# A change to a kernel

A Trainium2 kernel in raw Bass. Each change is traced through the code before it is run; then its result is given, and at the end why.

## The inputs

From the reference program:

~~~python
D_MODEL = 1024
BATCH = 1
SEQ = 256
DEPTH = 2
CHUNK = 64
HEAD_DIM = 64
N_SELF_HEADS = 12
N_DIFF_HEADS = 6
N_MEM_HEADS = 4
N_MEM = 256
SELF_WIDTH = N_SELF_HEADS * HEAD_DIM
MEM_WIDTH = N_MEM_HEADS * HEAD_DIM
IN_WIDTH = 3 * SELF_WIDTH + MEM_WIDTH
LEFT_CHUNKS = 8
BAND = (LEFT_CHUNKS + 1) * CHUNK
REL_CLIP = 128
N_REL = 2 * REL_CLIP + 1
Q_BLOCK = 128
D_FF = 2816
ROPE_THETA = 10000.0
EPS = 1e-6
NEG_INF = -1e30
N_MIXERS = 2
N_A_LAYERS = (DEPTH + 1) // 2
N_B_LAYERS = DEPTH // 2
DEPTH_2 = 1
N_MIXERS_2 = 3
N_LAYERS_A = len(range(0, DEPTH_2, N_MIXERS_2))
N_LAYERS_B = len(range(1, DEPTH_2, N_MIXERS_2))
N_LAYERS_C = len(range(2, DEPTH_2, N_MIXERS_2))
DEEPNORM_ALPHA = (2.0 * DEPTH_2) ** 0.25
DEEPNORM_BETA = (8.0 * DEPTH_2) ** -0.25
LN_EPS = 1e-5
A_HEADS = 8
A_HEAD_DIM = D_MODEL // A_HEADS
MOBA_BLOCK = 256
MOBA_TOPK = 3
MOBA_Q_CHUNK = 16
REL_BUCKETS = 32
REL_MAX_DIST = 128
B_GROUPS = 8
B_WIDTH = 2 * D_MODEL
B_CHUNK = 128
C_HEADS = 4
C_CHUNK = 64
def setup_inputs(seed=0):
    out = dict(first_inputs(seed))
    for name, value in second_inputs(seed + 1).items():
        if name != "x":
            out[name + "_2"] = value
    return out
def setup_inputs(seed=0):
    import zlib
    import numpy as np
    out = dict(_drawn_inputs(seed))
    spreads = {}
    factors = {'mem_norm': 6.696,
     'mem_q_norm': 8.0,
     'mem_k_norm': 8.0,
     'a_q_norm': 4.641,
     'a_k_norm': 6.18,
     'b_q_norm': 2.953,
     'b_k_norm': 2.827,
     'b_lambda_k1': 2.8,
     'b_lambda_k2': 2.752,
     'b_subln': 3.146,
     'moe_b_router_2': 2.833,
     'moe_b_gate_up_2': 8.0,
     'moe_b_down_2': 8.0}
    for name, (base, spread) in spreads.items():
        noise = np.random.default_rng([zlib.crc32(name.encode()), seed]).standard_normal(out[name].shape)
        drawn = base * np.exp(spread * noise) if base else spread * noise
        out[name] = __import__('jax').numpy.asarray(drawn.astype(out[name].dtype))
    for name, factor in factors.items():
        out[name] = (out[name] * factor).astype(out[name].dtype)
    return out
~~~

## The kernel

This version passes the check below. Parts that the changes do not touch are left out, as marked.

~~~python
from contextlib import ExitStack
import math
import numpy as np
import concourse.bass as bass
from concourse import mybir
F32 = mybir.dt.float32
F32R = mybir.dt.float32r
BF16 = mybir.dt.bfloat16
I32 = mybir.dt.int32
ALU = mybir.AluOpType
ACT = mybir.ActivationFunctionType
AX = mybir.AxisListType
P = 128
D = 1024
KT = D // P
TB = 2
S = TB * P
HD = 64
D_FF = 2816
SELF_W = 768
IN_W = 2560
IN_ORDER = (4, 0, 1, 2, 3)
N_E = 32
TOP_K = 4
NEG = -1e30
EPS = 1e-6
LN_EPS = 1e-5
ALPHA = 2.0 ** 0.25
LAMBDA_INIT = 0.8 - 0.6 * math.exp(-0.3)
LIMIT = 7.0
SWIGLU_ALPHA = 1.702
TRIG_STEPS = 20
BIG = 3e38
MOE_LOADS = 16 * 7
MASK_W = 4 * 128 + 64 + 32 + 34
PI_BELOW = 3.1415925
CH = 2048
RAW = 6
CUT = 3
AHEAD = 2
MOE_CUT, MOE_AHEAD = 4, 3
LAP = 6
FFN_PAIRS = D_FF // 256
FFN_C = 3 * FFN_PAIRS
KV_C, IN_C, OUT_C = 2, 10, 4
LAYER_C = 2 * FFN_C + KV_C + IN_C + OUT_C
MOBA_IN_C = 12
MOE_C0 = 2 * LAYER_C + MOBA_IN_C + OUT_C
EXPERT_C = 12
SLOTS = 64
ROUNDS = S // SLOTS
EV = ROUNDS * N_E + 2
REL_W = 256
def is_key(kind, tile):
    return tile >= 8 if kind == "moba" else 6 <= tile < 12 or tile >= 14
def n_diff(groups, n):
    return sum(g["diff"] for g in groups[:n + 1])
def build(nc, a, out):
    with ExitStack() as ctx:
        sem = lambda name: ctx.enter_context(nc.semaphore(name))
        def sb(name, shape, dt=F32, stack=ctx):
            return stack.enter_context(nc.sbuf_tensor("sb_" + name, shape, dt))
# ... lines 63 to 117 left out
        att.close()
        moe, routing = ExitStack(), ExitStack()
        xn_hi = sb("xn_hi", [P, TB, D], F32R, moe)
        xn_lo = sb("xn_lo", [P, TB, D], F32R, moe)
        pick = sb("pick", [P, 2, TB, P], F32R, moe)
        pickT = sb("pickT", [P, S], F32R, moe)
        slot_gate = sb("slot_gate", [P, 2], stack=moe)
        sel = sb("sel", [96, 2, P], BF16, moe)
        gate = sb("gate", [P, TB, EV], stack=moe)
        place = sb("place", [P, TB, EV], stack=moe)
        more_lo = ExitStack()
        w_lo3 = sb("w_lo3", [P, CH], F32R, more_lo)
        more_lo.close()
        ln = sb("ln", [P, 2, 2, D], stack=moe)
        crowd_i = sb("crowd_i", [P, 2], I32, moe)
        masks = sb("masks", [P, MASK_W], stack=moe)
        iota_row, before, ones = masks[:, 0:P], masks[:, P:2 * P], masks[:, 2 * P:3 * P]
        first_slots, fold = masks[:, 3 * P:4 * P], masks[:, 4 * P:4 * P + SLOTS]
        fold_logits = masks[0:2 * N_E, 4 * P + SLOTS:4 * P + SLOTS + N_E]
        onehot96 = masks[0:96, MASK_W - 34:MASK_W]
        wr2 = sb("wr2", [P, KT, 2, N_E], F32R, routing)
        wr = sb("wr", [P, KT, N_E], stack=routing)
        lgT = sb("lgT", [2 * N_E, S], stack=routing)
        lg = sb("lg", [P, TB, N_E], stack=routing)
        lg_row = sb("lg_row", [P, N_E], stack=routing)
        top8 = sb("top8", [P, TB, 8], stack=routing)
        needles = sb("needles", [P, TB, 8], stack=routing)
        rest = sb("rest", [P, TB, N_E], stack=routing)
        share = sb("share", [P, TB, N_E], stack=routing)
        counted = sb("counted", [P, TB, N_E], stack=routing)
        share_sum = sb("share_sum", [P, TB], stack=routing)
        chosen = sb("chosen", [P, TB, N_E], stack=routing)
        crowd = sb("crowd", [P, N_E + 4], stack=routing)
        routing.close()
        h_rows = sb("h_rows", [P, 2, 2, 512], stack=moe)
        m_g = sb("m_g", [P, 256], stack=moe)
        m_sig = sb("m_sig", [P, 256], stack=moe)
        m_u = sb("m_u", [P, 256], stack=moe)
        m_gu = sb("m_gu", [P, 256], stack=moe)
        m_act = sb("m_act", [P, 2, 256], stack=moe)
        moe.close()
        turned_rows.close()
        def cut_slot(c):
            s = c % (CUT if c < MOE_C0 else MOE_CUT)
            return (w_hi[:, s, :], w_lo[:, s, :]) if s < CUT else (w_hi3[:], w_lo3[:])
        ps = ctx.enter_context(nc.psum_tensor("ps", [P, 8, 512], F32))
        qk_flat = qkT[:].rearrange("p a b -> p (a b)")
        rel_rows = probT[:].rearrange("p a b c -> p (a b c)")
        mem = prob[:].rearrange("p a b c -> p (a b c)").rearrange("p (b d) -> p b d", b=TB)
        ext = nc.dram_tensor("ext", (3, 12, 512), F32)
        raw_loaded = [sem(f"raw_loaded{i}") for i in range(RAW)]
        hi_made, lo_made, chunk_used = sem("hi_made"), sem("lo_made"), sem("chunk_used")
        x_loaded, ident_loaded, rows_loaded = sem("x_loaded"), sem("ident_loaded"), sem("rows_loaded")
        small_loaded = sem("small_loaded")
        up_limited = sem("up_limited")
        flip_loaded = sem("flip_loaded")
        bias_loaded, bias_step, bias_made = sem("bias_loaded"), sem("bias_step"), sem("bias_made")
        gcol_turned, qscale_made = sem("gcol_turned"), sem("qscale_made")
        squared, ms_made, std_made, rstd_made, normed = (sem("squared"), sem("ms_made"), sem("std_made"),
# ... lines 177 to 188 left out
        qk_turned, q_copied, k_copied = sem("qk_turned"), sem("q_copied"), sem("k_copied")
        scored, max_made, prob_made, total_read, mixed, probT_turned, probT_made, pv_done, o_made = (
            sem("scored"), sem("max_made"), sem("prob_made"), sem("total_read"),
            sem("mixed"), sem("probT_turned"), sem("probT_made"), sem("pv_done"), sem("o_made"))
        sub_step, sub_ms, sub_std, sub_normed = sem("sub_step"), sem("sub_ms"), sem("sub_std"), sem("sub_normed")
        lam_step, lam_exp, trig_step, trig_sin, trig_gains = (sem("lam_step"), sem("lam_exp"), sem("trig_step"),
                                                              sem("trig_sin"), sem("trig_gains"))
        ln_step, ln_var, ln_std, ln_rows = sem("ln_step"), sem("ln_var"), sem("ln_std"), sem("ln_rows")
        moe_loaded, wr_cut, wr_ready, logits_done, logits_copied, logits_folded = (
            sem("moe_loaded"), sem("wr_cut"), sem("wr_ready"), sem("logits_done"), sem("logits_copied"),
            sem("logits_folded"))
        route_step, chosen_made, shifted, route_exp, crowd_done, crowd_made = (
            sem("route_step"), sem("chosen_made"), sem("shifted"), sem("route_exp"), sem("crowd_done"),
            sem("crowd_made"))
        xn_hi_made, xn_lo_made = sem("xn_hi_made"), sem("xn_lo_made")
        m_zero = sem("m_zero")
        picked, gathered, xs_hi_made, xs_lo_made = (sem("picked"), sem("gathered"), sem("xs_hi_made"),
                                                    sem("xs_lo_made"))
        limited, m_sig_made, m_gu_made, m_act_made = (sem("limited"), sem("m_sig_made"), sem("m_gu_made"),
                                                      sem("m_act_made"))
        h_read = sem("h_read")
        folded, m_hi_made, m_lo_made, pickT_turned, pickT_made, gate_made = (
            sem("folded"), sem("m_hi_made"), sem("m_lo_made"), sem("pickT_turned"), sem("pickT_made"),
            sem("gate_made"))
        y_hi_made, y_lo_made, scattered, last_scattered = (
            sem("y_hi_made"), sem("y_lo_made"), sem("scattered"), sem("last_scattered"))
        out_stored = sem("out_stored")
        block = ctx.enter_context(nc.Block())
        c_ffn1 = lambda i: i * LAYER_C
        c_kv = lambda i: i * LAYER_C + FFN_C
        c_in = lambda i: c_kv(i) + KV_C
        c_out = lambda i: c_in(i) + IN_C
        c_ffn2 = lambda i: c_out(i) + OUT_C
        c_moba = 2 * LAYER_C
        c_moba_out = c_moba + MOBA_IN_C
        round_laps = lambda r: (N_E * EXPERT_C // LAP) * r
        g_kv, g_in, g_out = (lambda i: 8 * i), (lambda i: 8 * i + 1), (lambda i: 8 * i + 6)
        g_moba, g_moba_out = 16, 22
# ... lines 227 to 252 left out
        def head_sums(n):
            return 24 if n == 1 else 8 * IN_ORDER[n - 1]
        def pr_width(kind):
            return 3 * D if kind == "moba" else IN_W
        def pr_view(kind):
            w = pr_width(kind)
            return pr[:, 0:TB * w].rearrange("p (b w) -> p b w", b=TB)
        def row_by_distance(heads):
            return rel_rows[0:heads, 512:1024]
        @block.sync
        def _(sp):
            def load_chunk(c, src, laps=0, shape=None):
                if c >= RAW or not isinstance(laps, int):
                    sp.wait_ge(lo_made, LAP * laps + (c - RAW + 1))
                dst = raw[:, c % RAW, :].rearrange("p (a n) -> p a n", a=shape)
                sp.dma_start(dst, src).then_inc(raw_loaded[c % RAW], 16)
# ... lines 269 to 276 left out
                def two_steps(it):
                    for jj in range(2):
                        j = 1 + jj + 2 * it
                        c = c0 + 2 + 3 * jj
                        load_chunk(c, gsrc(wg, j), it, shape=KT)
                        load_chunk(c + 1, gsrc(wu, j), it, shape=KT)
                        load_chunk(c + 2, dsl(j - 1), it, shape=2)
# ... lines 284 to 287 left out
            def product_chunks(c0, w, order):
                for n, col in enumerate(order):
                    for h in range(2):
                        src = w[h * 512:(h + 1) * 512, col * 512:(col + 1) * 512].rearrange("(k p) n -> p k n", p=P)
                        load_chunk(c0 + 2 * n + h, src, shape=4)
            def load_strips(n, heads, used):
                sp.wait_ge(ext_copied, n + 1)
                sp.dma_start(ext[n, 0:heads, :], row_by_distance(heads)).then_inc(ext_stored, 16)
                sp.wait_ge(ext_stored, 16 * (n + 1))
                sp.wait_ge(chunk_used, used)
                for h in range(heads):
                    src = bass.AP(ext, (n * 12 + h) * 512, [[1, P], [1, REL_W]])
                    sp.dma_start(strip[:, h, :], src).then_inc(strip_loaded, 16)
# ... lines 301 to 349 left out
            def expert_chunk(e, n, c, laps):
                if n < 8:
                    col = (n // 4) * 512 + ((n // 2) % 2) * D
                    h = n % 2
                    w = a["moe_w_gate_up_2"][0]
                else:
                    col = ((n - 8) % 2) * 512
                    h = (n - 8) // 2
                    w = a["moe_w_down_2"][0]
                src = w[bass.ds(e, 1), h * 512:(h + 1) * 512, col:col + 512].rearrange("e (k p) n -> p (e k) n", p=P)
                load_chunk(c, src, laps, shape=4)
            def expert_loads(r):
                with sp.Fori(0, N_E // 2 - 1) as it:
                    for n in range(MOE_AHEAD, MOE_AHEAD + 2 * EXPERT_C):
                        expert_chunk(2 * it + n // EXPERT_C, n % EXPERT_C, MOE_C0 + n, round_laps(r) + 4 * it)
                c = MOE_C0 + (N_E - 2) * EXPERT_C
                for n in range(MOE_AHEAD, MOE_AHEAD + 2 * EXPERT_C):
                    expert_chunk((N_E - 2 + n // EXPERT_C) % N_E, n % EXPERT_C, c + n, round_laps(r))
            for n in range(MOE_AHEAD):
                expert_chunk(0, n, MOE_C0 + n, 0)
            expert_loads(0)
            sp.wait_ge(crowd_made, 1)
            more = sp.value_load(crowd_i[0:1, 0:1], min_val=0, max_val=ROUNDS - 1)
            with sp.If(more > 0):
                with sp.Fori(1, more + 1) as r:
                    expert_loads(r)
            for b in range(TB):
                sp.wait_ge(ln_rows, TB + b + 1)
                sp.dma_start(out[0, b * P:(b + 1) * P, :], x[:, b, :]).then_inc(out_stored, 16)
            sp.wait_ge(out_stored, 16 * TB)
        @block.gpsimd
        def _(pool):
            pool.wait_ge(bias_loaded, 16 * 6)
            n = 0
            for t in range(3):
                src = qk_flat[0:96, t * D:(t + 1) * D]
                part = qk_flat[0:96, 3 * D:3 * D + 512].bitcast(BF16)
                for r in range(3):
                    if r:
                        pool.tensor_tensor(src, src, part, ALU.subtract).then_inc(bias_step, 1)
                        n += 1
                        pool.wait_ge(bias_step, n)
                    pool.tensor_copy(part, src).then_inc(bias_step, 1)
                    n += 1
                    pool.wait_ge(bias_step, n)
                    last = pool.tensor_copy(bias_parts[32 * r:32 * r + 32, t * D:(t + 1) * D],
                                            part[32 * r:32 * r + 32, :])
                    if t < 2 or r < 2:
                        last.then_inc(bias_step, 1)
                        n += 1
                        pool.wait_ge(bias_step, n)
            last.then_inc(bias_made, 1)
            pool.wait_ge(flip_loaded, 16)
            pool.wait_ge(bias_made, 1)
            pool.tensor_copy(flip_bf[:], flip[:]).then_inc(mask_made, 1)
            pool.wait_ge(mask_made, 1)
            pool.memset(chunk_mask[:], 0.0).then_inc(mask_made, 1)
            pool.wait_ge(mask_made, 2)
            pool.memset(chunk_mask[64:P, 192:REL_W], NEG).then_inc(mask_made, 1)
            pool.wait_ge(strip_loaded, 16 * 12)
            pool.wait_ge(mask_made, 3)
            pool.memset(strip[64:P, :, 192:REL_W], NEG).then_inc(strip_ready, 1)
        @block.scalar
        def _(sc):
            def cut(c, laps=0):
                sc.wait_ge(raw_loaded[c % RAW], 16 * (c // RAW + 1) + 16 * laps)
                if c >= CUT:
                    sc.wait_ge(chunk_used, c + 1 + LAP * laps - (CUT if c < MOE_C0 + MOE_AHEAD else MOE_CUT))
                sc.activation(cut_slot(c)[0], raw[:, c % RAW, :], ACT.Copy).then_inc(hi_made, 1)
            def warm(func):
                sc.activation(stat[:, 12:13], ident[:, 0:1], func)
            def norm(n, t, src, ready=None):
                warm(ACT.Sqrt)
                if t:
                    sc.wait_ge(turned, 4 * t)
                for b in range(TB):
                    if ready:
                        sc.wait_ge(x_updated, ready + b)
                    sc.activation(nat[:, b, :], src[:, b, :], ACT.Square,
                                  accum_out=stat[:, b:b + 1]).then_inc(squared, 1)
                sc.wait_ge(ms_made, n + 1)
                sc.activation(stat[:, 4:6], stat[:, 2:4], ACT.Sqrt).then_inc(std_made, 1)
            def turn(t, gain=None):
                for q in range(4):
                    sc.wait_ge(turned, 4 * t + q + 1)
                    if gain is None:
                        sc.activation(xT_hi[:, 2 * q:2 * q + 2, :].rearrange("p a b -> p (a b)"), ps[:, q, :],
                                      ACT.Copy).then_inc(turn_hi, 1)
                    else:
                        for k in (2 * q, 2 * q + 1):
                            ins = sc.activation(xT_hi[:, k, :], ps[:, q, (k % 2) * S:(k % 2 + 1) * S],
                                                ACT.Identity, scale=gcol[:, gain + k:gain + k + 1])
                        ins.then_inc(turn_hi, 1)
            def ffn_step(g, c, slot, laps=0):
                sc.wait_ge(chunk_used, c + 1 + LAP * laps)
                sc.activation(sig[:, slot, :], ps[:, 2 * slot, :], ACT.Sigmoid).then_inc(sig_made, 1)
                sc.wait_ge(act_made, g + 1)
                sc.activation(a_hi[:, slot, :], act[:, slot, :], ACT.Copy).then_inc(act_hi, 1)
# ... lines 448 to 480 left out
            def qk_copies(w, kind):
                for r in range(2):
                    for t in range(8):
                        if is_key(kind, 8 * r + t):
                            sc.wait_ge(qk_turned, 8 * w + 4 * r + t // 2 + 1)
                            sc.activation(qkT[:, 8 * r + t, :], ps[:, t // 2, (t % 2) * S:(t % 2 + 1) * S],
                                          ACT.Copy).then_inc(k_copied, 1)
            def attend(u0, groups):
                def exps(n):
                    g, u, p = groups[n], u0 + n, (u0 + n) % 2
                    sc.wait_ge(max_made, u + 1)
                    for h in range(4):
                        src = ps[:, 2 * p + h % 2, (h // 2) * S:(h // 2) * S + g["nk"] * P]
                        ins = sc.activation(prob[:, p, h, 0:g["nk"] * P], src, ACT.Exp, bias=soft[:, p, h:h + 1],
                                            accum_out=soft[:, p, 4 + h:5 + h])
                    ins.then_inc(prob_made, 1)
# ... lines 497 to 510 left out
            def layer_norm(n):
                warm(ACT.Sqrt)
                sc.wait_ge(ln_var, n + 1)
                sc.activation(stat[:, 4:6], stat[:, 2:4], ACT.Sqrt).then_inc(ln_std, 1)
            def head_roots(i, n):
                s0 = head_sums(n)
                sc.wait_ge(head_ms, 4 * i + n)
                sc.activation(sums[:, :, s0:s0 + 8], sums[:, :, s0:s0 + 8], ACT.Sqrt).then_inc(head_std, 1)
            def angles():
                sc.wait_ge(lam_step, 4)
                sc.activation(lam[:, 2:4], lam[:, 0:2], ACT.Exp).then_inc(lam_exp, 1)
                sc.wait_ge(trig_step, TRIG_STEPS)
                sc.activation(trig[:, :, 0, :], ang[:, 3, :].rearrange("p (b f) -> p b f", b=TB), ACT.Sin).then_inc(trig_sin, 1)
                sc.activation(trig[:, :, 1, :], ang[:, 2, :].rearrange("p (b f) -> p b f", b=TB), ACT.Sin).then_inc(trig_sin, 1)
            def memory_norm(i):
                sc.wait_ge(mem_loaded, 16 * (i + 1))
                norm(n_of(i, T_MEM), t_of(i, T_MEM), mem)
# ... lines 528 to 560 left out
            sc.wait_ge(moe_loaded, MOE_LOADS)
            sc.activation(wr2[:, :, 0, :], wr[:], ACT.Copy).then_inc(wr_cut, 1)
            layer_norm(0)
            turn(t_moe)
            for b in range(TB):
                sc.activation(xn_hi[:, b, :], x[:, b, :], ACT.Copy).then_inc(xn_hi_made, 1)
            warm(ACT.Exp)
            sc.wait_ge(logits_done, 1)
            sc.activation(lgT[:], ps[0:2 * N_E, 0, 0:S], ACT.Copy).then_inc(logits_copied, 1)
            sc.wait_ge(shifted, TB)
            sc.activation(share[:], share[:], ACT.Exp).then_inc(route_exp, 1)
            def gathered_rows(e, bank):
                sc.wait_ge(gathered, e + 1)
                sc.activation(xs[:, :, 0:SLOTS], ps[:, bank, :].rearrange("p (k s) -> p k s", k=KT),
                              ACT.Copy).then_inc(xs_hi_made, 1)
            def read_rows(half, up, bank, c, laps):
                sc.wait_ge(chunk_used, c + LAP * laps)
                sc.activation(h_rows[:, half, up, :], ps[:, bank, :], ACT.Copy).then_inc(h_read, 1)
            def sigmoid(e, half):
                sc.wait_ge(limited, 2 * e + half + 1)
                sc.activation(m_sig[:], m_g[:], ACT.Sigmoid, scale=SWIGLU_ALPHA).then_inc(m_sig_made, 1)
            def activations(e, half):
                sc.wait_ge(m_act_made, 2 * e + half + 1)
                sc.activation(m[:, 4 * half:4 * half + 4, 0:SLOTS],
                              m_act[:, half, :].rearrange("p (k s) -> p k s", k=4), ACT.Copy).then_inc(m_hi_made, 1)
            def outputs(e, par, bank):
                sc.wait_ge(scattered, e + 2)
                sc.wait_ge(gate_made, e + 2)
                sc.activation(y_hi[:], ps[:, bank:bank + 2, :].rearrange("p a b -> p (a b)"), ACT.Identity,
                              scale=slot_gate[:, par:par + 1]).then_inc(y_hi_made, 1)
            def expert(e, par, c, laps):
                g0 = 2 * par
                g1 = 2 - g0
                for n in range(EXPERT_C):
                    cut(c + n + MOE_AHEAD, laps)
                    if n == 5:
                        sigmoid(e, 0)
                    if n in (1, 3, 5, 7):
                        half, up = n // 4, (n // 2) % 2
                        read_rows(half, up, (g0, g1)[half] + up, c + n + 1, laps)
                    if n == 5:
                        sc.wait_ge(pickT_turned, e + 1)
                        sc.wait_ge(scattered, e + 2)
                        sc.activation(pickT[:], ps[:, g0 + 1, 0:S], ACT.Copy).then_inc(pickT_made, 1)
                        sc.activation(slot_gate[:, par:par + 1], ps[:, g0 + 1, S:S + 1], ACT.Copy).then_inc(gate_made, 1)
                    if n == 6:
                        activations(e, 0)
                    if n == 8:
                        sigmoid(e, 1)
                        activations(e, 1)
                    if n == 10:
                        gathered_rows(e + 1, g1 + 1)
                sc.wait_ge(chunk_used, c + EXPERT_C + LAP * laps)
                outputs(e, par, g0)
            warm(ACT.Sigmoid)
            outputs(-1, 1, 2)
            gathered_rows(0, 1)
            cut(MOE_C0 + AHEAD)
            def round_of_experts(r):
                with sc.Fori(0, N_E // 2) as it:
                    for par in range(2):
                        expert(2 * it + N_E * r + par, par, MOE_C0 + par * EXPERT_C, round_laps(r) + 4 * it)
            round_of_experts(0)
            sc.wait_ge(crowd_made, 1)
            more = sc.value_load(crowd_i[0:1, 0:1], min_val=0, max_val=ROUNDS - 1)
            with sc.If(more > 0):
                with sc.Fori(1, more + 1) as r:
# ... lines 628 to 630 left out
        def _(ve):
            def cut(c, laps=0):
                ve.wait_ge(hi_made, c + 1 + LAP * laps)
                hi, lo = cut_slot(c)
                ve.tensor_tensor(lo, raw[:, c % RAW, :], hi.bitcast(F32),
                                 ALU.subtract).then_inc(lo_made, 1)
            def norm(n, src):
                ve.wait_ge(squared, TB * (n + 1))
                ve.tensor_scalar(stat[:, 2:4], stat[:, 0:2], 1.0 / D, EPS, ALU.mult, ALU.add).then_inc(ms_made, 1)
                ve.wait_ge(std_made, n + 1)
                ve.reciprocal(stat[:, 6:8], stat[:, 4:6]).then_inc(rstd_made, 1)
                ve.wait_ge(rstd_made, n + 1)
                for b in range(TB):
                    ve.tensor_scalar(nat[:, b, :], src[:, b, :], stat[:, 6 + b:7 + b], None, ALU.mult).then_inc(normed, 1)
# ... lines 645 to 658 left out
            def ffn_step(g, c, slot, laps=0):
                ve.wait_ge(sig_made, g + 1)
                ve.tensor_tensor(gated[:, slot, :], ps[:, 2 * slot, :], sig[:, slot, :], ALU.mult).then_inc(gated_made, 1)
                ve.wait_ge(gated_made, g + 1)
                ve.wait_ge(chunk_used, c + 2 + LAP * laps)
                ve.tensor_tensor(act[:, slot, :], ps[:, 2 * slot + 1, :], gated[:, slot, :], ALU.mult).then_inc(act_made, 1)
                ve.wait_ge(act_hi, g + 1)
                ve.tensor_tensor(a_lo[:, slot, :], act[:, slot, :], a_hi[:, slot, :].bitcast(F32),
                                 ALU.subtract).then_inc(act_lo, 1)
            def ffn_phase(f, c0, other=None):
# ... lines 669 to 682 left out
                for b in range(TB):
                    ve.scalar_tensor_tensor(out=x[:, b, :], in0=ps[:, 4 + 2 * b:6 + 2 * b, :].rearrange("p a b -> p (a b)"),
                                            scalar=0.5, in1=x[:, b, :], op0=ALU.mult, op1=ALU.add).then_inc(x_updated, 1)
            def project(g0, c0, n_groups, add=None, heads_of=None, stats=False):
                for n in range(n_groups):
                    g, c = g0 + n, c0 + 2 * n
# ... lines 689 to 701 left out
                    ve.scalar_tensor_tensor(out=cols, in0=cols, scalar=add, in1=ps[:, bank:bank + 2, :],
                                            op0=ALU.mult, op1=ALU.add).then_inc(proj_read, 1)
                    if stats:
                        ve.wait_ge(proj_read, g + 1)
                        for b in range(TB):
                            ve.bn_stats(row_stats[:, b, n, :], x[:, b, 512 * n:512 * (n + 1)]).then_inc(ln_step, 1)
            def heads(t, n):
                return t.rearrange("p (h d) -> p h d", h=n)
            head_steps = [0]
            def head_norms(i, n):
                def step(ins):
                    ins.then_inc(head_step, 1)
                    head_steps[0] += 1
                def all_steps():
                    ve.wait_ge(head_step, head_steps[0])
# ... lines 717 to 730 left out
                eight = sums[:, :, s0:s0 + 8]
                ve.tensor_scalar(eight, eight, 1.0 / HD, EPS, ALU.mult, ALU.add).then_inc(head_ms, 1)
                ve.wait_ge(head_std, 4 * i + n)
                step(ve.reciprocal(eight, eight))
# ... lines 735 to 759 left out
            def qk_copies(w, kind):
                for r in range(2):
                    for t in range(8):
# ... lines 763 to 771 left out
                        else:
                            scale = qscale[:, 2:3] if kind == "rel" else HD ** -0.5
                        ve.tensor_scalar(qkT[:, tile, :], src, scale, None, ALU.mult).then_inc(q_copied, 1)
            def attend(u0, groups):
                def lead(n):
                    g, u, p = groups[n], u0 + n, (u0 + n) % 2
                    ve.wait_ge(scored, u + 1)
                    s = ps[:, 2 * p:2 * p + 2, :].rearrange("p a (c k) -> p c a k", c=2)
                    if u >= 2:
                        ve.wait_ge(probT_turned, u - 1)
                    for c in range(2):
                        ins = ve.tensor_reduce(soft[:, p, 2 * c:2 * c + 2], s[:, c, :, 0:g["nk"] * P], AX.X, ALU.max, negate=True)
                    ins.then_inc(max_made, 1)
# ... lines 785 to 805 left out
                def outputs(n):
# ... lines 807 to 811 left out
                    if g["diff"]:
# ... lines 813 to 817 left out
                        ve.wait_ge(sub_step, 2 * m - 1)
                        ve.tensor_reduce(sums[:, g["b"], h0:h0 + 2], heads(sq, 2), AX.X, ALU.add).then_inc(sub_step, 1)
                    else:
                        ve.tensor_tensor(heads(dst, k), heads(src, k),
# ... lines 822 to 831 left out
            def layer_norm(n):
# ... lines 833 to 836 left out
                ve.wait_ge(ln_step, 4 * (n + 1) + 2 * TB * n + TB)
                ve.tensor_scalar(stat[:, 2:4], mean_var[:, :, 1], LN_EPS, None, ALU.add).then_inc(ln_var, 1)
                for b in range(TB):
                    ve.scalar_tensor_tensor(out=x[:, b, :], in0=x[:, b, :], scalar=mean_var[:, b, 0:1],
# ... lines 841 to 846 left out
                    ve.scalar_tensor_tensor(out=x[:, b, :], in0=x[:, b, :], scalar=stat[:, 6 + b:7 + b],
                                            in1=ln[:, n, 1, :], op0=ALU.mult, op1=ALU.add).then_inc(ln_rows, 1)
            ve.wait_ge(gcol_turned, 1)
            ve.tensor_copy(gcol[:, 0:70], ps[:, 0, 0:70]).then_inc(qscale_made, 1)
# ... lines 851 to 855 left out
            def angles():
                ve.wait_ge(small_loaded, 16 * 9)
                for n in range(2):
                    ve.tensor_tensor(ang[:, n, 0:HD], bc[:, 128 * n:128 * n + 64], bc[:, 128 * n + 64:128 * n + 128],
                                     ALU.mult).then_inc(lam_step, 1)
                    ve.wait_ge(lam_step, 2 * n + 1)
                    ve.tensor_reduce(lam[:, n:n + 1], ang[:, n, 0:HD], AX.X, ALU.add).then_inc(lam_step, 1)
                ve.wait_ge(lam_exp, 1)
                ve.tensor_tensor(lam[:, 4:5], lam[:, 2:3], lam[:, 3:4], ALU.subtract).then_inc(lam_step, 1)
                ve.wait_ge(lam_step, 5)
                ve.tensor_scalar(lam[:, 5:6], lam[:, 4:5], LAMBDA_INIT, None, ALU.add).then_inc(lam_step, 1)
                t = [0]
                def step(ins):
                    ins.then_inc(trig_step, 1)
                    t[0] += 1
                    ve.wait_ge(trig_step, t[0])
# ... lines 872 to 900 left out
            for i in range(2):
# ... lines 902 to 921 left out
                if i == 1:
                    ve.wait_ge(sub_step, 2 * 6)
                    ve.tensor_scalar(sums[:, :, 0:6], sums[:, :, 0:6], 1.0 / P, EPS, ALU.mult, ALU.add).then_inc(sub_ms, 1)
                    ve.wait_ge(sub_std, 1)
                    ve.reciprocal(sums[:, :, 0:6], sums[:, :, 0:6]).then_inc(sub_step, 1)
# ... lines 927 to 960 left out
            def route(*steps):
                for ins in steps:
                    ins.then_inc(route_step, 1)
                r[0] += len(steps)
                ve.wait_ge(route_step, r[0])
# ... lines 966 to 968 left out
            route(ve.tensor_tensor(lg[:], ps[:, 0, S:S + TB * N_E].rearrange("p (b e) -> p b e", b=TB),
                                   lg_row[:].unsqueeze(1).to_broadcast([P, TB, N_E]), ALU.add))
            route(*[ve.max(top8[:, b, :], lg[:, b, :]) for b in range(TB)])
            route(ve.tensor_copy(needles[:, :, 0:TOP_K], top8[:, :, 0:TOP_K]))
            route(*[ve.match_replace(rest[:, b, :], needles[:, b, :], lg[:, b, :], -BIG) for b in range(TB)])
# ... lines 974 to 978 left out
            counts = ps[:, 0, S + TB * N_E:S + (TB + 3) * N_E]
            route(ve.scalar_tensor_tensor(out=counted[:], in0=counts[:, 0:TB * N_E].rearrange("p (b e) -> p b e", b=TB),
                                          scalar=1.0, in1=chosen[:], op0=ALU.add, op1=ALU.mult))
            route(*[ve.tensor_scalar(place[:, :, N_E * k:N_E * (k + 1)], counted[:], float(-1 - k * SLOTS), None, ALU.add)
                    for k in range(ROUNDS)])
            def picks(e, par):
                for b in range(TB):
                    ins = ve.tensor_scalar(pick[:, par, b, :], iota_row, place[:, b, bass.ds(e, 1)], None, ALU.is_equal)
                ins.then_inc(picked, 1)
            def bias_rows(e, par):
                ve.tensor_scalar(sel[:, par, :], first_slots[0:96, :], onehot96[:, bass.ds(e, 1)], None,
                                 ALU.mult).then_inc(picked, 1)
            def gathered_rows(e, bank):
                ve.wait_ge(xs_hi_made, e + 1)
                ve.tensor_tensor(xs[:, :, SLOTS:P], ps[:, bank, :].rearrange("p (k s) -> p k s", k=KT),
                                 xs[:, :, 0:SLOTS].bitcast(F32), ALU.subtract).then_inc(xs_lo_made, 1)
            def limits(e, half, bank):
                n = 2 * e + half + 1
                ve.wait_ge(folded, n)
                ve.tensor_scalar(m_g[:], ps[:, bank, 0:256], LIMIT, None, ALU.min).then_inc(limited, 1)
                ve.tensor_scalar(m_u[:], ps[:, bank, 256:512], LIMIT, -LIMIT, ALU.min, ALU.max).then_inc(up_limited, 1)
                ve.wait_ge(limited, n)
                ve.wait_ge(up_limited, n)
                ve.scalar_tensor_tensor(out=m_gu[:], in0=m_u[:], scalar=1.0, in1=m_g[:], op0=ALU.add,
                                        op1=ALU.mult).then_inc(m_gu_made, 1)
            def activations(e, half):
                n = 2 * e + half + 1
                ve.wait_ge(m_gu_made, n)
                ve.wait_ge(m_sig_made, n)
                ve.tensor_tensor(m_act[:, half, :], m_gu[:], m_sig[:], ALU.mult).then_inc(m_act_made, 1)
            def low_activations(e, half):
                ve.wait_ge(m_hi_made, 2 * e + half + 1)
                ks = slice(4 * half, 4 * half + 4)
                ve.tensor_tensor(m[:, ks, SLOTS:P], m_act[:, half, :].rearrange("p (k s) -> p k s", k=4),
                                 m[:, ks, 0:SLOTS].bitcast(F32), ALU.subtract).then_inc(m_lo_made, 1)
            def outputs(e, par, bank):
                ve.wait_ge(y_hi_made, e + 2)
                ve.scalar_tensor_tensor(out=y_lo[:], in0=ps[:, bank:bank + 2, :].rearrange("p a b -> p (a b)"),
                                        scalar=slot_gate[:, par:par + 1], in1=y_hi[:].bitcast(F32),
                                        op0=ALU.mult, op1=ALU.subtract).then_inc(y_lo_made, 1)
            def expert(e, e_in_round, par, c, laps):
                g0 = 2 * par
                g1 = 2 - g0
                for n in range(EXPERT_C):
                    cut(c + n + MOE_AHEAD, laps)
                    if n == 1:
                        picks(e + 1, 1 - par)
                        bias_rows(e_in_round + 1, 1 - par)
# ... lines 1027 to 1032 left out
                    if n == 8:
                        limits(e, 1, g1)
                        activations(e, 1)
                        low_activations(e, 1)
                    if n == 10:
                        gathered_rows(e + 1, g1 + 1)
                outputs(e, par, g0)
            picks(0, 0)
            bias_rows(0, 0)
            ve.wait_ge(route_exp, 1)
            route(ve.tensor_tensor(share[:], share[:], chosen[:], ALU.mult))
            route(ve.tensor_reduce(share_sum[:], share[:], AX.X, ALU.add))
            route(ve.reciprocal(share_sum[:], share_sum[:]))
            route(*[ve.tensor_scalar(gate[:, b, 0:ROUNDS * N_E].rearrange("p (k e) -> p k e", k=ROUNDS),
                                     share[:, b, :].unsqueeze(1).to_broadcast([P, ROUNDS, N_E]),
                                     share_sum[:, b:b + 1], None, ALU.mult) for b in range(TB)])
            route(ve.tensor_reduce(crowd[:, N_E:N_E + 1], counts[:, TB * N_E:(TB + 1) * N_E], AX.X, ALU.max))
            route(ve.tensor_scalar(crowd[:, N_E + 1:N_E + 2], crowd[:, N_E:N_E + 1], float(SLOTS), None, ALU.is_gt))
            for k in range(2, ROUNDS):
# ... lines 1052 to 1058 left out
            def round_of_experts(r):
                with ve.Fori(0, N_E // 2) as it:
                    for par in range(2):
                        expert(2 * it + N_E * r + par, 2 * it + par, par, MOE_C0 + par * EXPERT_C,
                               round_laps(r) + 4 * it)
# ... lines 1064 to 1070 left out
            for b in range(TB):
                ve.scalar_tensor_tensor(out=x[:, b, :], in0=x[:, b, :], scalar=ALPHA,
                                        in1=ps[:, 4 + 2 * b:6 + 2 * b, :].rearrange("p a b -> p (a b)"),
                                        op0=ALU.mult, op1=ALU.add).then_inc(x_updated, 1)
                ve.wait_ge(x_updated, 8 + b + 1)
                for h in range(2):
# ... lines 1077 to 1079 left out
        def _(pe):
            def three(o, l_hi, l_lo, r_hi, r_lo, start, stop):
                pe.matmul(o, l_hi, r_hi, start=start, stop=False)
                pe.matmul(o, l_hi, r_lo, start=False, stop=False)
                return pe.matmul(o, l_lo, r_hi, start=False, stop=stop)
            def turn(src, ready, count):
                for b in range(TB):
                    pe.wait_ge(ready, count + b)
                    for q in range(4):
                        for k in (2 * q, 2 * q + 1):
                            o = (k % 2) * S + b * P
                            ins = pe.transpose(ps[:, q, o:o + P], src[:, b, k * P:(k + 1) * P], ident[:])
                        if b == TB - 1:
                            ins.then_inc(turned, 1)
            def turned_tile(t, k):
                if k % 2 == 0:
                    pe.wait_ge(turn_lo, 4 * t + k // 2 + 1)
            def ffn_in(c, bank, laps=0, t=None):
                pe.wait_ge(lo_made, c + 1 + LAP * laps)
                s = c % CUT
                for f in range(2):
                    for k in range(KT):
                        if t is not None and f == 0:
                            turned_tile(t, k)
                        w = slice(k * 256 + f * P, k * 256 + (f + 1) * P)
                        ins = three(ps[:, bank, f * S:(f + 1) * S], w_hi[:, s, w], w_lo[:, s, w],
                                    xT_hi[:, k, :], xT_lo[:, k, :], k == 0, k == KT - 1)
                ins.then_inc(chunk_used, 1)
            def ffn_out(c, slot, g, first=False, last=False, laps=0):
                pe.wait_ge(act_lo, g + 1)
                pe.wait_ge(lo_made, c + 1 + LAP * laps)
                s = c % CUT
                for k in range(2):
                    for b in range(TB):
                        for h in range(2):
                            l = slice(k * S + b * P, k * S + (b + 1) * P)
                            w = slice(k * D + h * 512, k * D + (h + 1) * 512)
                            ins = three(ps[:, 4 + 2 * b + h, :], a_hi[:, slot, l], a_lo[:, slot, l],
                                        w_hi[:, s, w], w_lo[:, s, w], first and k == 0, last and k == 1)
                ins.then_inc(chunk_used, 1)
# ... lines 1120 to 1123 left out
                def step(slot, c, laps, first, g):
                    if not first:
                        pe.wait_ge(act_made, g - 1)
                    ffn_in(c, 2 * slot, laps)
                    ffn_in(c + 1, 2 * slot + 1, laps)
                    ffn_out(c + 2, 1 - slot, g - 1, first=first, laps=laps)
# ... lines 1130 to 1154 left out
            def turn_qk(w, kind):
                v = pr_view(kind)
                for r in range(2):
                    for t in range(8):
                        tile = 8 * r + t
                        if r == 1 and t % 2 == 0:
                            for tt in (t, t + 1):
                                if is_key(kind, tt):
                                    pe.wait_ge(k_copied, 8 * w + 1 + sum(is_key(kind, m) for m in range(tt)))
                                else:
                                    pe.wait_ge(q_copied, 8 * w + 1 + sum(not is_key(kind, m) for m in range(tt)))
                        for b in range(TB):
                            if kind != "moba" and tile >= 14:
# ... lines 1168 to 1317 left out
            pe.matmul(counts[:, 2 * N_E:3 * N_E], ones, chosen[:, 1, :], start=False, stop=True).then_inc(crowd_done, 1)
            def gather(bank, par):
                for k in range(KT):
                    o = ps[:, bank, k * SLOTS:(k + 1) * SLOTS]
                    for b in range(TB):
                        slots = pick[:, par, b, 0:SLOTS]
                        pe.matmul(o, xn_hi[:, b, k * P:(k + 1) * P], slots, start=b == 0, stop=False)
                        ins = pe.matmul(o, xn_lo[:, b, k * P:(k + 1) * P], slots, start=False, stop=b == 1)
                ins.then_inc(gathered, 1)
            def scatter():
                for b in range(TB):
                    for h in range(2):
                        o = ps[:, 4 + 2 * b + h, :]
                        l, r = pickT[:, b * P:(b + 1) * P], slice(h * 512, (h + 1) * 512)
                        pe.matmul(o, l, y_hi[:, r], start=False, stop=False, skip_group_check=True)
                        ins = pe.matmul(o, l, y_lo[:, r], start=False, stop=False, skip_group_check=True)
                return ins
            def bias(bank, col, par):
                pe.matmul(ps[:, bank, :], sel[:, par, :], bias_parts[:, col:col + 512], start=True, stop=False)
            def rows(src, c, bank, h, laps, stop):
                pe.wait_ge(lo_made, c + 1 + LAP * laps)
                hi, lo = cut_slot(c)
                for k in range(4):
                    w = slice(k * 512, (k + 1) * 512)
                    pe.matmul(ps[:, bank, :], src[:, 4 * h + k, :], hi[:, w], start=False, stop=False)
                    ins = pe.matmul(ps[:, bank, :], src[:, 4 * h + k, :], lo[:, w], start=False,
                                    stop=stop and k == 3)
                ins.then_inc(chunk_used, 1)
            def fold_half(e, half, bank):
                pe.wait_ge(h_read, 4 * e + 2 * half + 2)
                for up in range(2):
                    for k in range(4):
                        o = 256 * up + SLOTS * k
                        ins = pe.matmul(ps[:, bank, o:o + SLOTS], h_rows[:, half, up, k * P:(k + 1) * P], fold,
                                        start=True, stop=True)
                ins.then_inc(folded, 1)
            def expert(e, par, c, laps):
                g0 = 2 * par
# ... lines 1356 to 1393 left out
            def round_of_experts(r):
                with pe.Fori(0, N_E // 2) as it:
                    for par in range(2):
                        expert(2 * it + N_E * r + par, par, MOE_C0 + par * EXPERT_C, round_laps(r) + 4 * it)
# ... lines 1398 to 1405 left out
NAMES = ["x", "mem", "positions", "ffn1_norm", "ffn1_w_gate", "ffn1_w_up", "ffn1_w_down", "mix_norm", "mem_norm",
# ... lines 1407 to 1435 left out
def kernel(**inputs):
# ... lines 1437 to 1440 left out
    for name, v in [(n, inputs[n]) for n in NAMES] + list(constants().items()):
        v = np.ascontiguousarray(v)
        arrays["in_" + name] = v
        aps[name] = nc.dram_tensor("in_" + name, v.shape, mybir.dt.from_np(v.dtype), kind="ExternalInput").ap()
    out = nc.dram_tensor("out", (1, S, D), F32, kind="ExternalOutput").ap()
# ... lines 1446 to 1449 left out
~~~

## The check

Each version is built for the chip and then run in the instruction-level simulator with its race detector on. The run must end, and the outputs must be finite and agree with the reference within bounds. A version can fail by a data race, a semaphore race, a deadlock, NaN or inf, wrong values, a read of memory that it has not written, or a refusal by the build. The simulator fills memory that was never written with NaN and refuses most reads of bytes that still belong to an earlier tile.

## Change 1, to the kernel above

~~~diff
--- before.py
+++ after.py
@@ -29,6 +29,7 @@
 LAMBDA_INIT = 0.8 - 0.6 * math.exp(-0.3)
 LIMIT = 7.0
 SWIGLU_ALPHA = 1.702
+SIG_LIMIT = 1.0 / (1.0 + math.exp(-SWIGLU_ALPHA * LIMIT))
 TRIG_STEPS = 20
 BIG = 3e38
 MOE_LOADS = 16 * 7
@@ -150,7 +151,6 @@
         crowd = sb("crowd", [P, N_E + 4], stack=routing)
         routing.close()
         h_rows = sb("h_rows", [P, 2, 2, 512], stack=moe)
-        m_g = sb("m_g", [P, 256], stack=moe)
         m_sig = sb("m_sig", [P, 256], stack=moe)
         m_u = sb("m_u", [P, 256], stack=moe)
         m_gu = sb("m_gu", [P, 256], stack=moe)
@@ -204,8 +204,7 @@
         m_zero = sem("m_zero")
         picked, gathered, xs_hi_made, xs_lo_made = (sem("picked"), sem("gathered"), sem("xs_hi_made"),
                                                     sem("xs_lo_made"))
-        limited, m_sig_made, m_gu_made, m_act_made = (sem("limited"), sem("m_sig_made"), sem("m_gu_made"),
-                                                      sem("m_act_made"))
+        m_sig_made, m_gu_made, m_act_made = sem("m_sig_made"), sem("m_gu_made"), sem("m_act_made")
         h_read = sem("h_read")
         folded, m_hi_made, m_lo_made, pickT_turned, pickT_made, gate_made = (
             sem("folded"), sem("m_hi_made"), sem("m_lo_made"), sem("pickT_turned"), sem("pickT_made"),
@@ -383,6 +382,10 @@
             n = 0
             for t in range(3):
                 src = qk_flat[0:96, t * D:(t + 1) * D]
+                if t == 1:
+                    pool.tensor_scalar(src, src, 1.0, None, ALU.add).then_inc(bias_step, 1)
+                    n += 1
+                    pool.wait_ge(bias_step, n)
                 part = qk_flat[0:96, 3 * D:3 * D + 512].bitcast(BF16)
                 for r in range(3):
                     if r:
@@ -576,9 +579,12 @@
             def read_rows(half, up, bank, c, laps):
                 sc.wait_ge(chunk_used, c + LAP * laps)
                 sc.activation(h_rows[:, half, up, :], ps[:, bank, :], ACT.Copy).then_inc(h_read, 1)
-            def sigmoid(e, half):
-                sc.wait_ge(limited, 2 * e + half + 1)
-                sc.activation(m_sig[:], m_g[:], ACT.Sigmoid, scale=SWIGLU_ALPHA).then_inc(m_sig_made, 1)
+            def sigmoid(e, half, bank):
+                n = 2 * e + half
+                sc.wait_ge(folded, n + 1)
+                if half or not isinstance(e, int):
+                    sc.wait_ge(m_act_made, n)
+                sc.activation(m_sig[:], ps[:, bank, 0:256], ACT.Sigmoid, scale=SWIGLU_ALPHA).then_inc(m_sig_made, 1)
             def activations(e, half):
                 sc.wait_ge(m_act_made, 2 * e + half + 1)
                 sc.activation(m[:, 4 * half:4 * half + 4, 0:SLOTS],
@@ -594,7 +600,7 @@
                 for n in range(EXPERT_C):
                     cut(c + n + MOE_AHEAD, laps)
                     if n == 5:
-                        sigmoid(e, 0)
+                        sigmoid(e, 0, g0)
                     if n in (1, 3, 5, 7):
                         half, up = n // 4, (n // 2) % 2
                         read_rows(half, up, (g0, g1)[half] + up, c + n + 1, laps)
@@ -606,7 +612,7 @@
                     if n == 6:
                         activations(e, 0)
                     if n == 8:
-                        sigmoid(e, 1)
+                        sigmoid(e, 1, g1)
                         activations(e, 1)
                     if n == 10:
                         gathered_rows(e + 1, g1 + 1)
@@ -995,17 +1001,17 @@
             def limits(e, half, bank):
                 n = 2 * e + half + 1
                 ve.wait_ge(folded, n)
-                ve.tensor_scalar(m_g[:], ps[:, bank, 0:256], LIMIT, None, ALU.min).then_inc(limited, 1)
-                ve.tensor_scalar(m_u[:], ps[:, bank, 256:512], LIMIT, -LIMIT, ALU.min, ALU.max).then_inc(up_limited, 1)
-                ve.wait_ge(limited, n)
+                ve.tensor_scalar(m_u[:], ps[:, bank, 256:512], LIMIT + 1.0, 1.0 - LIMIT, ALU.min,
+                                 ALU.max).then_inc(up_limited, 1)
                 ve.wait_ge(up_limited, n)
-                ve.scalar_tensor_tensor(out=m_gu[:], in0=m_u[:], scalar=1.0, in1=m_g[:], op0=ALU.add,
+                ve.scalar_tensor_tensor(out=m_gu[:], in0=ps[:, bank, 0:256], scalar=LIMIT, in1=m_u[:], op0=ALU.min,
                                         op1=ALU.mult).then_inc(m_gu_made, 1)
             def activations(e, half):
                 n = 2 * e + half + 1
                 ve.wait_ge(m_gu_made, n)
                 ve.wait_ge(m_sig_made, n)
-                ve.tensor_tensor(m_act[:, half, :], m_gu[:], m_sig[:], ALU.mult).then_inc(m_act_made, 1)
+                ve.scalar_tensor_tensor(out=m_act[:, half, :], in0=m_sig[:], scalar=SIG_LIMIT, in1=m_gu[:], op0=ALU.min,
+                                        op1=ALU.mult).then_inc(m_act_made, 1)
             def low_activations(e, half):
                 ve.wait_ge(m_hi_made, 2 * e + half + 1)
                 ks = slice(4 * half, 4 * half + 4)
~~~

### Trace

1. The hunks in order.
   - `SIG_LIMIT` is a new Python constant, sigmoid(1.702 × 7).
   - The SBUF tensor `m_g` (256 fp32 per partition) goes.
   - The semaphore `limited` goes.
   - GpSimd gets an in-place `tensor_scalar(src, src, 1.0, ...)` on `qk_flat[0:96, D:2D]`, counted on `bias_step`.
   - ScalarE `sigmoid` takes a bank. It waits on `folded`, then `m_act_made`, reads `ps[:, bank, 0:256]` and writes `m_sig`.
   - Its callers pass `g0` for half 0 and `g1` for half 1.
   - VectorE `limits` clips up+1 into `m_u`, then forms `m_gu` from `ps[:, bank, 0:256]` and `m_u`.
   - VectorE `activations` applies `min(m_sig, SIG_LIMIT)` and multiplies by `m_gu`.

2. Does the added 1.0 reach the up bias only? `expert_chunk` uses `col = (n // 4) * 512 + ((n // 2) % 2) * D`, so n = 2, 3, 6, 7 fall in columns 1024 to 2047. Those are the up columns, and `t == 1` covers the same 1024 columns. The gate (t = 0) and down (t = 2) columns are untouched. The add covers all 96 rows, so each of the three 32-row groups starts from the same shifted value before its bf16 parts are peeled off. `bias()` sums those parts through `sel`, giving up+1 in PSUM.

3. Is the GpSimd count still consistent? At t = 0 there are three copies into `part`, two subtracts and three copies into `bias_parts`, which is eight increments. The new add makes n = 9 and `pool.wait_ge(bias_step, n)` follows it, so the copy into `part` sees the finished add. At t = 2, r = 2 only `bias_made` is incremented, as before. The initial load is covered by `bias_loaded, 16 * 6`. Input and output are SBUF, both from partition 0; GpSimd touches no PSUM here.

4. Is the arithmetic the same? Clipping u to [-7, 7] and adding 1 equals clipping u+1 to [-6, 8]; the code gives min 8.0, max -6.0. `m_gu` is min(g, 7) times that. Sigmoid is monotone, so capping sigmoid(1.702 g) at `SIG_LIMIT` equals sigmoid of the capped g. With g = 10 both forms use sigmoid(11.914); with g = -3 neither cap acts. A value error is not found.

5. Are the new operands legal? In `m_gu`, `in0` is PSUM and `in1` is SBUF, so VectorE has one PSUM tensor input. In `activations` both inputs are SBUF tensors covering all partitions. ScalarE may read fp32 PSUM. All outputs of the changed operations are SBUF.

6. What orders reuse of `m_sig`? For e = 0, half 0 the wait is `m_act_made >= 0`, trivially met. For half 1 it is `>= 1`, for e = 1, half 0 `>= 2`, and for e = 31, half 1 `>= 63`. Each says the preceding reader finished, so the overwrite is covered. `m_gu` and `m_u` stay with VectorE, with waits on `up_limited` and `m_gu_made` for the read-after-write steps.

7. Could the new waits form a cycle? Sigmoid n needs fold n, and the previous product on VectorE. The old wait on `limited` already needed fold n, because `limits` begins with `ve.wait_ge(folded, n)`. For half 1, ScalarE's own `activations(e, 0)` at n == 6 has already waited for that product. No new dependence goes back to a later event.

8. Which waits left with `limited`? The old ScalarE wait put sigmoid after VectorE's read of the gate half, and its input was SBUF. The removed VectorE wait guarded only `m_g`. Now sigmoid begins on `sc.wait_ge(folded, n + 1)` with its n = 2e + half. `limits` begins on `folded` at the same value, 2e + half + 1. So does anything order ScalarE's PSUM read against VectorE's?

9. Take e = 0, half 1, where both callers are printed. par = 0 gives g0 = 0, g1 = 2. At n == 8 ScalarE runs `sigmoid(e, 1, g1)`: it waits for `folded >= 2` and `m_act_made >= 1`, then reads bank 2, columns 0 to 255. VectorE at n == 8 runs `limits(e, 1, g1)`: it waits for `folded >= 2`, then reads bank 2, columns 256 to 511 for `m_u`, and columns 0 to 255 for `m_gu`. `m_act_made >= 1` belongs to half 0, which VectorE passed earlier. VectorE waits for `m_sig_made` only in `activations`, after both PSUM reads. ScalarE waits for neither `up_limited` nor `m_gu_made`. Nothing orders the two engines between the fold and the end of those reads.

10. Do disjoint columns, or the fact that both are reads, help? The Trainium skill's PSUM page says ScalarE and VectorE must not touch one bank and quadrant together, reads against reads included, disjoint columns included. Both operands cover all 128 partitions, so every quadrant is shared. Columns 256 to 511 are in the same 2 KiB bank. One fold increment releases both engines, so overlap is also the likely timing. The printed code elsewhere separates such pairs: `ffn_step` waits on `sig_made`, `gathered_rows` on `xs_hi_made`, `outputs` on `y_hi_made`.

11. Does PE overwrite a bank under the new ScalarE read? `m_act_made` follows `m_sig_made`, and `m_hi_made` and `m_lo_made` follow that. The PE waits in `expert` are left out, so this remains open and carries no weight. The half-0 call of `limits` is also left out; half 1 suffices.

12. Weighing: arithmetic, bias columns, `m_sig` reuse and the wait graph close. The first fault met is the unordered ScalarE and VectorE access to one PSUM bank, present for each expert's half 1 starting with bank 2. What remains uncertain is whether the check counts a read against a read. The forecast is a race report for a PSUM bank conflict.

Verdict before the run: it fails with a data race (chance of passing: 27 in 100).

### Result

The version failed with a data race.

~~~text
PsumBankConflict: PSUM bank conflict (core 0): Activation READ(ps) and the earlier DVE READ(ps) both use PSUM bank 0, partitions 0-31, and nothing orders them: the earlier instruction is DVE instruction #777 and engine Activation is only synchronized with DVE instructions through #770.
Prior Instruction I-3861 : DVE TensorScalarPtr wait:S[folded]>=R[DVE_tmp_3858] out=[dt.float32@sb_m_u_set:[[256, 128], [1, 256]]] in=[dt.float32@ps_set+256:[[4096, 128], [1, 256]], 8, -6] op0=AluOpType.min reverse0=False op1=AluOpType.max reverse1=False apply_transpose=False is_tensor_scalar_addr=False is_scalar_tensor_tensor=False is_tensor_tensor_scan=False negate_second_output=False  update:S[up_limited]++1
Current Instruction I-2177 : ACT Activation wait:S[m_act_made]>=R[Activation_tmp_2171] out=[dt.float32@sb_m_sig_set:[[256, 128], [1, 256]]] in=[dt.float32@ps_set:[[4096, 128], [1, 256]], 0, 1.702, 0] func=ActivationFunctionType.Sigmoid  update:S[m_sig_made]++1
~~~

## Trying a fix

Step 9 found this fault, in bank 2; the message shows it in bank 0. Activation I-2177 is `sigmoid`, synchronized only through DVE #770; DVE #777, I-3861, is the `m_u` read with bounds 8 and -6. `sigmoid` needs a wait on `m_gu_made`, after both reads.

~~~diff
--- before.py
+++ after.py
@@ -583,4 +583,5 @@
                 n = 2 * e + half
                 sc.wait_ge(folded, n + 1)
+                sc.wait_ge(m_gu_made, n + 1)
                 if half or not isinstance(e, int):
                     sc.wait_ge(m_act_made, n)
~~~

`m_gu_made` at `n + 1` follows both VectorE reads of the bank, and VectorE's `activations` still waits for `m_sig_made`, so both directions are ordered for both halves. The same `limits` call formerly raised `limited`, and its product needs nothing from this sigmoid, so no new cycle appears. The main risk is a left-out PE wait on `up_limited`, which no longer covers the last PSUM read; the later `m_hi_made` chain likely does. Chance of passing: 88 in 100.

The patched version passed the check.

The run confirms that a ScalarE wait on `m_gu_made` clears the conflict; nothing was run on a chip. The patch cures the fault and keeps the whole change. It gives up the overlap of the sigmoid with the `m_gu` product, and makes the `folded` wait in `sigmoid` redundant. The cause's "needs a wait on `m_gu_made`" is too strict: VectorE waiting on `m_sig_made` before both reads would also order them. The patch's forecast guessed at left-out PE waits, and its claim for both halves rests on the half-0 call of `limits`, which is also left out.

## Why change 1 failed

The rule that decides the case is on the Trainium skill's PSUM page: ScalarE and VectorE may not access one bank and quadrant at the same time, two reads at disjoint columns included. Before the change, the sigmoid read `m_g` in SBUF, and `limited` put it after VectorE's read of the gate half. On the chip, such reads raise `PSUM_COLLISION` and mostly return wrong data when they overlap in time.

The trace in hindsight. The forecast was right, by the real cause. Steps 8 to 10 decided it, and they hold. Step 9 traced half 1 of the first expert; the same lines leave the same gap wherever the sigmoid and `limits` share a bank. Step 3 is inexact at t = 2, r = 2, where the subtract and the copy into `part` still increment `bias_step`, and only the copy into `bias_parts` goes to `bias_made` instead. Step 12's doubt, whether "the check counts a read against a read", is settled: it does. On step 11's doubt, whether PE overwrites a bank under the ScalarE read, the check found no such fault in the patched version; the PE waits themselves stay unread, and the verdict did not rest on them.

To carry over. When a change makes ScalarE read PSUM directly instead of an SBUF copy made by VectorE, check that semaphore waits order it against every VectorE access to the same bank and quadrant, reads and disjoint columns included.
